# A change to a kernel

A Trainium2 kernel in Tile. Each change is traced through the code before it is run; then its result is given, and at the end why.

## The inputs

From the reference program:

~~~python
D_MODEL = 1024
BATCH = 1
SEQ = 256
DEPTH = 1
GRID_W = 64
CTX_LEN = 256
W_CONV = 1024
CONV_K = 31
W_LRU = 1024
LRU_HEADS = 8
LRU_HEAD_DIM = W_LRU // LRU_HEADS
LRU_CONV_K = 4
LRU_C = 8.0
N_GROUPS = 4
EXPERTS_PER_GROUP = 4
N_EXPERTS = N_GROUPS * EXPERTS_PER_GROUP
TOP_K_IN_GROUP = 2
D_EXPERT = 512
EPS = 1e-6
SPLITS = (W_CONV, 2 * W_CONV, 2 * W_CONV + W_LRU, 2 * W_CONV + 2 * W_LRU, 2 * W_CONV + 2 * W_LRU + D_MODEL)
REC0 = 2 * W_CONV + W_LRU
REC1 = 2 * W_CONV + 2 * W_LRU
IN_COLS = 2 * W_CONV + 2 * W_LRU + 2 * D_MODEL
kernel_name = "hybrid_conformer_rglru_hmoe_prefix_block"
~~~

## The kernel

This version passes the check below. Parts that the changes do not touch are left out, as marked.

~~~python
from contextlib import ExitStack
import concourse.bass as bass
import concourse.tile as tile
from concourse import mybir
from concourse._compat import with_exitstack
F32 = mybir.dt.float32
F32R = mybir.dt.float32r
BF = mybir.dt.bfloat16
I32 = mybir.dt.int32
AF = mybir.ActivationFunctionType
ALU = mybir.AluOpType
AX = mybir.AxisListType
PSUM = bass.MemoryType.PSUM
D = 1024
N = 256
NEXP = 16
FE = 512
EPS = 1e-6
XR0 = 3072
CAP = 64
STATIC = (8, 9, 10, 11)
NB = 15
NT = 8
NS = 2
WARM = (3, 3, 13, 3)
NR = 3
ROW = 96
# ... lines 28 to 31 left out
PLAN = "0:p0 0:w 0:k0 2:a 3:Z 3:b0 3:b1 3:m0 3:m1 4:A00 4:B00 4:F0 5:W0 5:k1 6:k2 8:V 8:m3 8:F1 9:F2 9:g0 9:m2 10:A01 11:W3 13:K0 13:k3 13:F3 14:W1 15:A02 15:X0 15:B01 16:C0 17:K1 17:K2 17:A03 18:K3 19:B02 21:A04 22:p1 23:A05 23:R000 23:U 23:G 24:B03 24:B04 25:R001 25:A06 26:W2 26:R010 28:F6 29:R011 29:F4 29:A07 30:Q00 30:F5 30:E01 30:K4 31:E00 32:F7 32:Q01 32:B05 32:X1 33:K5 34:C1 34:I000 35:K6 35:B06 35:g1 36:K7 37:S000 37:I010 37:A08 38:I001 39:I011 39:N00 40:N01 40:S001 41:S011 42:R100 43:R101 43:B07 43:D0 44:B08 44:A09 44:R110 45:N02 45:R111 45:N03 46:E11 47:N10 47:A10 48:N11 50:S010 50:B09 51:E10 51:A11 51:N12 51:A12 52:B10 53:N13 55:B11 55:Q10 56:I101 56:I100 57:A13 60:T10 61:B12 61:S101 63:Q11 63:S100 64:A14 64:B13 64:I111 65:A15 66:S111 66:I110 67:T11 69:B14 70:S110 71:B15 76:D1 79:T00"
VECS = (("g_mix", 1), ("b_shift", 1), ("b_scale", 1), ("b_half", 5), ("bxr", 1), ("conv_b", 1), ("ln_g", 1), ("ln_b", 1),
        ("lcw", 4), ("lcb", 1), ("lam_f", 1), ("lam_b", 1), ("brf", 1), ("bif", 1), ("brb", 1), ("bib", 1))
VI = {name: sum(n for _, n in VECS[:i]) for i, (name, _) in enumerate(VECS)}
NVEC = sum(n for _, n in VECS)
RANKS = (2, 4, 0, 6, 8)
# ... lines 38 to 40 left out
def hybrid_block(ctx: ExitStack, tc: tile.TileContext, a, out):
    nc = tc.nc
    in_order = [True]
    def io(ins):
        if in_order[0] is True or in_order[0] == ins.ins.engine:
            tc.keep_in_program_order(ins)
        return ins
    V, P, S, T = nc.vector, nc.gpsimd, nc.scalar, nc.tensor
    dma, dma2, dma3 = nc.sync.dma_start, nc.scalar.dma_start, nc.gpsimd.dma_start
    def keep_order(engines, since=0):
        for e in engines:
            before = None
            for ins in nc.cur_bb.bb.instructions[since:]:
                if ins.engine == e.engine:
                    if before is not None:
                        tc.add_manual_dep(ins, before, mybir.DependencyInfo(mybir.DependencyClass.NoSync,
                                                                            mybir.DependencyReason.DATA),
                                          reason="program order")
                    before = ins.name
    def pool(stack, name, side="left", **kw):
        return stack.enter_context(tc.tile_pool(name=name, bufs=1, side=side, **kw))
    cp = pool(ctx, "const")
    bp = pool(ctx, "big")
    wp = pool(ctx, "weights")
    front = ctx.enter_context(ExitStack())
    fp = pool(front, "front")
    ps = ctx.enter_context(tc.tile_pool(name="ps", bufs=1, space=PSUM))
    def big(shape, dt, name):
        return bp.tile(list(shape), dt, name=name, tag="b8", bufs=NB)
    def half(shape, dt=F32, name="t1"):
        return cp.tile(list(shape), dt, name=name, tag="t1", bufs=NS)
    def tmp(shape, dt=F32, name="t2"):
        return cp.tile(list(shape), dt, name=name, tag="t2", bufs=NT)
    def bank(tag, bufs, shape=(128, 512), dt=F32):
        return ps.tile(list(shape), dt, name=tag, tag=tag, bufs=bufs)
    def accum(i):
        return bank(("acca", "accb")[i % 2], 2)
    def misc(shape=(128, 512), dt=F32):
        return bank("misc", 2, shape, dt)
    def side_bank(shape=(128, 512)):
        return bank("side", 2, shape)
    def raw_tile(shape):
        return wp.tile(list(shape), F32, name="raw", tag="raw", bufs=NR)
    def bcast_rows(ap, n):
        return bass.AP(tensor=ap.tensor, offset=ap.offset, ap=[[0, 128], [1, n]])
    def after(ins, event):
        tc.add_manual_dep(ins.ins, event.ins.name,
                          mybir.DependencyInfo(mybir.DependencyClass.NoSync, mybir.DependencyReason.DATA),
                          reason="prefetch order")
    cc = fp.tile([128, 8, 2], F32, name="cc")
    io(dma(cc, a["cond"]))
    vecs = fp.tile([128, 8, NVEC], F32, name="vecs")
    io(dma2(vecs, a["vecs"]))
    xin = big([128, 2, D], F32, "xin")
    xv = a["x"][0].rearrange("(b p) d -> p b d", p=128)
    io(dma(xin, xv))
    jp = tmp([128, 128], I32, name="jp")
    io(P.iota(jp, pattern=[[1, 128]], base=0, channel_multiplier=-1))
    slots0 = cp.tile([128, 129], F32, name="slots0")
    io(P.iota(slots0, pattern=[[1, 129]], base=0, channel_multiplier=0,
           allow_small_or_imprecise_dtypes=True))
    slots = slots0[:, 1:129]
    ident = cp.tile([128, 128], F32, name="ident")
    io(V.tensor_scalar(ident, jp, 0.0, None, op0=ALU.is_equal))
    utri = cp.tile([128, 128], BF, name="utri")
    io(V.tensor_scalar(utri, jp, 0.0, None, op0=ALU.is_gt))
    onesb = cp.tile([128, 128], BF, name="onesb")
    io(V.memset(onesb, 1.0))
    tri4 = cp.tile([128, 4, 4], F32, name="tri4")
    io(V.tensor_tensor(tri4, slots0[:, 0:4, None].to_broadcast([128, 4, 4]),
                       slots0[:, None, 0:4].to_broadcast([128, 4, 4]), op=ALU.is_gt))
    inv = fp.tile([128, 128], F32, name="inv")
    io(V.memset(inv, 1.0 / D))
    bsel = fp.tile([38, 6], F32R, name="bsel")
    io(V.tensor_scalar(bsel, jp[0:38, 0:6], 0.0, None, op0=ALU.is_equal))
    io(V.tensor_scalar(bsel[32:38, :], jp[32:38, 32:38], 0.0, None, op0=ALU.is_equal))
    rsel = fp.tile([128, 4], F32, name="rsel")
    idh = ident.rearrange("p (h i r) -> p h i r", h=2, i=2)
    io(V.tensor_tensor(rsel.rearrange("p (i r) -> p i r", i=2), idh[:, 0, :, 0:2], idh[:, 1, :, 0:2], op=ALU.add))
    th = fp.tile([128, 8, 2], F32, name="th")
    io(S.activation(th, cc, AF.Tanh, scale=0.5))
    sc = fp.tile([128, 8, 32], F32, name="sc")
    io(V.memset(sc, 0.0))
    io(V.scalar_tensor_tensor(th, th, 1.0, cc, op0=ALU.add, op1=ALU.mult))
# ... lines 125 to 127 left out
    def ada_load(n):
        g, k = n // 8 + 1, n % 8
        ada_w[n] = raw_tile([128, 2048])
        dma(ada_w[n], a["w_rows"][g - 1, :, k])
    def ada_step(n):
        g, k = n // 8, n % 8
        if k == 0:
            ada_sum[g] = misc()
        for j in range(4):
            T.matmul(ada_sum[g][32 * j:32 * j + 32, :], sc[:, k], ada_w[n][:, 512 * j:512 * j + 512],
                     start=(k == 0), stop=(k == 7))
    def ada_store(g):
        arow = tmp([128, 512], name="arow")
        S.activation(arow, ada_sum[g], AF.Copy)
        dma(adas[g], arow.rearrange("(j r) c -> j r c", r=32)[:, 0, :])
    wsc, wraw = {}, {}
    def wload(src):
        raw = raw_tile((128, 4, 512))
        io(dma(raw, src))
        return raw
    for s4, c0 in enumerate((1024, 0, 1024, 0)):
        for i in range(2):
            wsc[s4, i] = big([128, 8, 256], F32, "wsc")
            io(dma(wsc[s4, i], a["w_mod"][s4, i]))
        wraw[c0, s4 // 2] = wload(a["w_in"][c0 // 512, s4 // 2])
    MAGIC = 0x5F3759DF
    def rsqrt(m, shape, alloc, e=V):
        y = alloc(shape, "rsy")
        t = alloc(shape, "rst")
        h = alloc(shape, "rsh")
        io(e.tensor_scalar(y.bitcast(I32), m.bitcast(I32), 1, None, op0=ALU.logical_shift_right))
        io(e.tensor_scalar(y.bitcast(I32), y.bitcast(I32), -1, MAGIC, op0=ALU.mult, op1=ALU.add))
        io(e.tensor_scalar(h, m, -0.5, None, op0=ALU.mult))
        n = shape[1]
        for _ in range(3):
            if n == 2:
                for b in range(n):
                    bs = slice(b, b + 1)
                    io(e.scalar_tensor_tensor(t[:, bs], y[:, bs], h[:, bs], y[:, bs], op0=ALU.mult, op1=ALU.mult))
                for b in range(n):
                    bs = slice(b, b + 1)
                    io(e.scalar_tensor_tensor(y[:, bs], t[:, bs], 1.5, y[:, bs], op0=ALU.add, op1=ALU.mult))
            else:
                io(e.tensor_tensor(t, y, y, op=ALU.mult))
                io(e.tensor_tensor(t, t, h, op=ALU.mult))
                io(e.scalar_tensor_tensor(y, t, 1.5, y, op0=ALU.add, op1=ALU.mult))
        return y
    def row_rstd(ssq, name):
        m = cp.tile([128, 2], F32, name=name)
        io(V.tensor_scalar(m, ssq, EPS, None, op0=ALU.add))
        return rsqrt(m, [128, 2], lambda s, n: cp.tile(s, F32, name=name + n))
    xnT = [big([128, 4, 512], F32, f"xnT{i}") for i in range(2)]
    def norm_scaled(si, src):
        xn = big([128, 2, D], F32, "xn")
        ssq = cp.tile([128, 2], F32, name=f"ssq{si}")
        for b in range(2):
            io(S.activation(xn[:, b], src[:, b], AF.Square, scale=1.0 / 32.0, accum_out=ssq[:, b:b + 1]))
        rs = row_rstd(ssq, f"rm{si}")
        for b in range(2):
            io(S.activation(xn[:, b], src[:, b], AF.Copy, scale=rs[:, b:b + 1]))
        return xn
    def norm_turned(si, xn, bs=(0, 1)):
        for b in bs:
            for h in range(2):
                pt = bank("side" if si == 0 and b else "misc", 2, (128, 4, 128))
                for q in range(4):
                    t = 4 * h + q
                    io(T.transpose(pt[:, q, :], xn[:, b, 128 * t:128 * t + 128], ident))
                c0 = 256 * si + 128 * b
                io(V.tensor_copy(xnT[h][:, :, c0:c0 + 128], pt))
# ... lines 198 to 202 left out
    mod = fp.tile([128, 2, 2, 8], F32, name="mod")
    gsc = fp.tile([128, 2, 8], F32, name="gsc")
    def modulate(rr, c0, ts):
        hxs = {}
        for t in ts:
            hxs[t] = tmp([128, 256], name="hxt")
            io(V.tensor_scalar(hxs[t], xnT[t // 4][:, t % 4, c0:c0 + 256], gsc[:, rr, t:t + 1], mod[:, 0, rr, t:t + 1],
                               op0=ALU.mult, op1=ALU.add))
            io(S.activation(hxh[t // 4][:, t % 4, c0:c0 + 256], hxs[t], AF.Copy))
        for t in ts:
            hi, lo = (x[t // 4][:, t % 4, c0:c0 + 256] for x in (hxh, hxl))
            io(V.tensor_tensor(lo, hxs[t], hi.bitcast(F32), op=ALU.subtract))
    def modulation_sums(s4):
        pm = misc((128, 256))
        for i in range(2):
            for k in range(8):
                r = 64 * (k % 2) + 32 * i
                io(T.matmul(pm[r:r + 32, :], sc[:, k], wsc[s4, i][:, k], start=(k < 2), stop=(k > 5)))
        arow = tmp([128, 256], name="arow")
        io(S.copy(arow, pm))
        return arow
    def modulation(s4, arow):
        pa = side_bank((128, 2, 2, 2))
        ts = slice(2 * s4, 2 * s4 + 2)
        for q in range(2):
            io(T.matmul(pa[:, q].rearrange("p i r -> p (i r)"), arow[:, 128 * q:128 * q + 128], rsel,
                        start=True, stop=True))
        io(V.tensor_tensor(mod[:, :, :, ts], pa.rearrange("p q i r -> p i r q"),
                        vecs[:, ts, VI["b_shift"]:VI["b_shift"] + 2].rearrange("p q i -> p i q")[:, :, None].to_broadcast([128, 2, 2, 2]), op=ALU.add))
        io(V.scalar_tensor_tensor(gsc[:, :, ts], mod[:, 1, :, ts], 1.0,
                               vecs[:, None, ts, VI["g_mix"]].to_broadcast([128, 2, 2]), op0=ALU.add, op1=ALU.mult))
        modulate(0, 256, (2 * s4, 2 * s4 + 1))
    def wsplit_half(raw, q):
        w = wp.tile([128, 2, 2, 512], F32R, name="ws", tag="ws", bufs=4)
        src = raw[:, 2 * q:2 * q + 2]
        S.activation(w[:, 0], src, AF.Copy)
        io(V.tensor_tensor(w[:, 1], src, w[:, 0].bitcast(F32), op=ALU.subtract))
        return [(w[:, 0, k], w[:, 1, k]) for k in range(2)]
    def wsplit(raw):
        return wsplit_half(raw, 0) + wsplit_half(raw, 1)
    def mms(ops, start, stop, w=1, paired=False):
        m = len(ops) // 2
        n = [(i, pr) for i in range(len(ops)) for pr in ((0, 0), (0, 1) if w == 0 else (1, 0))] + \
            [(i, (1, 0) if w == 0 else (0, 1)) for i in range(len(ops))]
        first = {i: n.index((i, (0, 0))) for i in range(m)}
        for j, (i, pr) in enumerate(n):
            o, l, r = ops[i]
            ins = io(T.matmul(o, l[pr[0]], r[pr[1]], start=start and first.get(i) == j and not (paired and i % 2),
                              stop=stop and j >= len(n) - m and not (paired and i % 2 == 0)))
        return ins
    last = [None]
    def add_bias(o, bhl, i, stop=False):
        io(T.matmul(o, bsel[:, i:i + 1].to_broadcast([38, 128]), bhl, start=True, stop=stop))
# ... lines 256 to 273 left out
    def tile_of(o, t):
        return o[t // 2][:, 256 * (t % 2):256 * (t % 2) + 256]
    def cut(w, t):
        return [x[:, 128 * t:128 * t + 128] for x in w]
    def hx(kk):
        return [x[kk // 4][:, kk % 4, 256:512] for x in (hxh, hxl)]
    def to_cm(src, alt=False):
        pt = bank("side" if alt else "misc", 2, (128, 4, 128))
        for q in range(4):
            io(T.transpose(pt[:, q, :], src[:, 128 * q:128 * q + 128], ident))
        return pt
    zd = tc.dram_tile([2, 4, 32, 4, 4 * ROW], F32, name="zd")
    z4s, csw, cps = {}, {}, {}
    def conv_fetch(t):
        z4s[t] = big([128, 4 * 4 * ROW], F32, "z4")
        src = zd[t // 4, t % 4].rearrange("c i x -> c (i x)")
        n = 4 * 4 * ROW - 4
        dma3(z4s[t][:, 0:n], bass.AP(tensor=src.tensor, offset=src.offset, ap=[[4 * 4 * ROW, 32], [1, 4], [1, n]]))
    def conv_weights(u):
        csw[u] = big([128, 2, 4, 8, 32], F32, "csw")
        dma(csw[u], a["conv_s"][:, 2 * u:2 * u + 2])
    def conv(t):
        if t % 2 == 0:
            cps[t // 2] = side_bank((128, 2, 256))
        o = cps[t // 2][:, t % 2]
        z = z4s[t].rearrange("p (i r w) -> p i r w", i=4, r=4)
        for m in range(8):
            for i in range(4):
                T.matmul(o[32 * i:32 * i + 32], csw[t // 2][:, t % 2, i, m], z[:, i, :, 4 * m:4 * m + 64],
                         start=(m == 0), stop=(m == 7))
        S.activation(yc[:, t], o, AF.Identity, bias=vec("conv_b", t))
    og = {}
    hb = fp.tile([128, 8, 5], F32, name="hb")
    def glu_tanh(h):
        ths, us = ([tmp([128, 2, 256], name=n) for _ in range(2)] for n in ("th", "us"))
        for t in range(4):
            io(S.activation(ths[t // 2][:, t % 2], tile_of(og[1024 + 512 * h], t), AF.Tanh, scale=0.5,
                            bias=hb[:, 4 * h + t, 1:2]))
        return ths, us
    def glu_half(ts, h):
        for t in range(4):
            io(S.activation(ts[1][t // 2][:, t % 2], tile_of(og[512 * h], t), AF.Identity, scale=0.5,
                            bias=hb[:, 4 * h + t, 0:1]))
    zs = []
    def pads(h):
        zs.append(big([128, 4, 4, ROW], F32, f"zpad{h}"))
        P.memset(zs[h][:, :, :, 0:15], 0.0)
        P.memset(zs[h][:, :, :, 79:ROW], 0.0)
    def glu(h, ts):
        z = zs[h]
        for p in range(2):
            th, us = (x[p].rearrange("p q (r w) -> p q r w", r=4) for x in ts)
            V.scalar_tensor_tensor(z[:, 2 * p:2 * p + 2, :, 15:79], th, 1.0, us, op0=ALU.add, op1=ALU.mult)
        for i in range(4):
            dma3(zd[h, :, :, i].rearrange("t c x -> c t x"), z[32 * i:32 * i + 32].rearrange("c t r w -> c t (r w)"))
    def glu_split(c0, h):
        for q in range(2):
            wglu[c0, 2 * h + q] = wsplit_half(wraw[c0, h], q)
    def glu_product(c0, s4):
        mms([(tile_of(og[c0], t), cut(wglu[c0, s4][k], t), hx(2 * s4 + k)) for k in range(2) for t in range(4)],
            start=(s4 == 0), stop=(s4 == 3), w=0, paired=True)
# ... lines 335 to 337 left out
    def fetch(n):
        if n < 2 * len(cols):
            h, c0 = n % 2, cols[n // 2]
            wraws[n] = wload(a["w_in"][c0 // 512, h])
    def cast(n, q):
        if n < 2 * len(cols):
            wparts[n, q] = wsplit_half(wraws[n], q)
    def product(n, q):
        h, c0 = n % 2, cols[n // 2]
        both = XR0 <= c0 < XR0 + D
        if h + q == 0:
            outs[c0] = [accum(t) for t in range(4 if both else 2)]
        o, w = outs[c0], wparts[n, q]
        ks = [4 * h + 2 * q + k for k in range(2)]
        last[0] = mms([(o[t] if both else tile_of(o, t), cut(w[k % 2], t),
                        (hxh[k // 4][:, k % 4], hxl[k // 4][:, k % 4]) if both else hx(k)) for k in ks for t in range(4)],
                      start=(h + q == 0), stop=(h + q == 2), w=0, paired=not both)
    warm = bank("accb", 2)
    for _ in range(WARM0):
# ... lines 357 to 378 left out
    ct = big([128, 2, D], F32, "ct")
    dma(ct, a["ctx"][0].rearrange("(b p) d -> p b d", p=128))
    fetch(1)
    modulation(3, pms)
    def vec(name, t, off=0):
        i = VI[name] + off
        return vecs[:, t, i:i + 1]
    def c16(name):
        return fp.tile([128, 8, 2], F32, name=name)
# ... lines 388 to 393 left out
        V.scalar_tensor_tensor(ab, mx, 2.0, lam, op0=ALU.mult, op1=ALU.add)
        yield
        V.tensor_scalar(ab, ab, 87.0, None, op0=ALU.min)
# ... lines 397 to 422 left out
        V.tensor_tensor(ee, ee, sx, op=ALU.mult)
        yield
        V.tensor_scalar(zz, ee, 2.0, None, op0=ALU.add)
# ... lines 426 to 428 left out
        V.tensor_tensor(zz, zz, ee, op=ALU.mult)
        yield
        V.tensor_tensor(z2, zz, zz, op=ALU.mult)
# ... lines 432 to 439 left out
        V.tensor_tensor(pol, pol, zz, op=ALU.mult)
        yield
        V.scalar_tensor_tensor(pol, pol, 2.0, mx, op0=ALU.mult, op1=ALU.add)
# ... lines 443 to 445 left out
        V.tensor_scalar(p4, pol, 4.0, None, op0=ALU.mult)
# ... lines 447 to 457 left out
    def some_constants():
        for _ in range(23):
            next(consts, None)
    def router_weights():
        dma(wr, a["w_route"])
        dma(br20, bcast_rows(a["b_route"], 20))
    cns = []
    wex = (a["w_gate"][0], a["w_up"][0], a["w_down"][0])
    PAT = "b" * (sum(L0) + sum(L1)) + "r" * NR + "wwww" + "b" * L2
    groups = [("s", 0, 4)] + [("d", r, 4 if r == 8 else 2) for r in RANKS]
    chunks = []
    for g, (_, _, ne) in enumerate(groups):
# ... lines 470 to 474 left out
    nxt = [0, 0]
    eps = []
    def chunk_tile(m):
        nxt[1] += 1
        kind = PAT[(nxt[1] - 1) % len(PAT)]
        if kind == "b":
            return big([128, m, 2048 // m], F32, "ew")
        tag, bufs = {"r": ("raw", NR), "w": ("ws", 4)}[kind]
        return wp.tile([128, m, 2048 // m], F32, name="ew", tag=tag, bufs=bufs)
    def load_chunk(p, key, i, h, kk, idx=None):
        m = kk // 2
        t = wt[p, key, i, h] = chunk_tile(m)
        if idx is None:
            src = wex[key][STATIC[groups[p][1] + i]].rearrange("(p k) c -> p k c", k=kk)
            return dma(t, src[:, m * h:m * h + m, :])
        return P.indirect_dma_start(out=t.rearrange("p k c -> p (k c)"), out_offset=None,
                                    in_=wex[key].rearrange("e (r k) c -> (e r) (k c)", k=m),
                                    in_offset=bass.IndirectOffsetOnAxis(ap=idx[:, i, h:h + 1], axis=0))
    def next_items():
        pd = eps[0].tile([128, 2, 2], F32, name="pd", tag="pd", bufs=2)
        wd = eps[0].tile([128, 2, 2], F32, name="wd", tag="wd", bufs=2)
        idx = eps[0].tile([128, 2, 2], I32, name="idx", tag="idx", bufs=2)
        for i in range(2):
            m = eps[0].tile([128, 1], F32, name="im", tag="im", bufs=2)
            sel = eps[0].tile([128, 16], F32, name="isel", tag="isel", bufs=2)
            q = eps[0].tile([128, 2, 16], F32, name="iq", tag="iq", bufs=2)
# ... lines 501 to 514 left out
    def load(n, event=None):
        for c in chunks[nxt[0]:nxt[0] + n]:
            kind, r, ne = groups[c[0]]
            ins = load_chunk(*c, idx=None if kind == "s" else idxd[:, r:r + ne])
            if event is not None:
                after(ins, event)
            nxt[0] += 1
    yc = big([128, 8, 256], F32, "yc")
# ... lines 523 to 526 left out
    def gate_weights(g):
        gws[g] = big([128, 2, 2, 4, 128], F32, "gw")
        for d in range(2):
            for m in range(2):
                dma(gws[g][:, d, m], wrec[d][m][4 * g:4 * g + 4].rearrange("h i j -> i h j"))
    def branch_in(g):
        o = outs[XR0 + 512 * g]
        xrs[g] = [tmp([128, 2, 256], name="xr") for _ in range(4)]
        for t in range(4):
            S.activation(xrs[g][t].rearrange("p s n -> p (s n)"), o[t], AF.Identity, bias=vec("bxr", 4 * g + t))
    def branch_conv(g):
        xc = xcs[g] = big([128, 4, 2, 256], F32, "xc")
        for t in range(4):
            ct_ = 4 * g + t
            xr = xrs[g][t]
            S.activation(xc[:, t], xr, AF.Identity, scale=vec("lcw", ct_, 2), bias=vec("lcb", ct_))
            for j, (o0, o1) in ((0, (2, 256)), (1, (1, 256)), (3, (0, 255))):
                xo = xc[:, t, :, o0:o1]
                V.scalar_tensor_tensor(xo, xr[:, :, o0 + j - 2:o1 + j - 2], vec("lcw", ct_, j), xo,
                                       op0=ALU.mult, op1=ALU.add)
    def gate_product(g, d, m, t, dst):
        o1 = side_bank()
        T.matmul(o1, gws[g][:, d, m, t], xcs[g][:, t].rearrange("p s n -> p (s n)"), start=True, stop=True)
        i = VI["brf"] + 2 * d + m
        S.activation(dst, o1, AF.Sigmoid, bias=vecs[:, 4 * g + t, i:i + 1])
    def decay(g, d, ts):
        if 0 in ts:
            las[g, d] = big([128, 4, 512], F32, "la")
            lts[g, d] = big([128, 4, 512], F32, "lt")
        la, lt = las[g, d], lts[g, d]
        for t in ts:
            gate_product(g, d, 0, t, la[:, t])
            S.activation(lt[:, t], la[:, t], AF.Tanh, scale=p4[:, 4 * g + t, d:d + 1])
    def exps(g, d):
        for t in range(4):
            la = las[g, d][:, t]
            S.activation(la, la, AF.Exp, scale=n8[:, 4 * g + t, d:d + 1])
    def roots(g, d):
        S.activation(lts[g, d], lts[g, d], AF.Sqrt)
    def drive(g, d, ts):
        la, lt, xc = las[g, d], lts[g, d], xcs[g]
        for t in ts:
            sg = tmp([128, 512])
            gate_product(g, d, 1, t, sg)
            V.tensor_tensor(sg, sg, xc[:, t].rearrange("p s n -> p (s n)"), op=ALU.mult)
            V.scalar_tensor_tensor(lt[:, t], la[:, t], 1.0, lt[:, t], op0=ALU.add, op1=ALU.mult)
            V.tensor_tensor(lt[:, t], lt[:, t], sg, op=ALU.mult)
# ... lines 574 to 590 left out
    def gelu(h, part):
# ... lines 592 to 594 left out
        for p in range(2):
            y, q2 = gel[h][0][p], gel[h][1][p]
            if part == 0:
                for t in range(2 * p, 2 * p + 2):
                    S.activation(y[:, 256 * (t % 2):256 * (t % 2) + 256], tile_of(oy, t), AF.Identity, scale=0.5,
                                 bias=hb[:, 4 * h + t, 2:3])
                S.activation(q2, y, AF.Square)
# ... lines 602 to 604 left out
            if part == 2:
                S.activation(q2, q2, AF.Tanh, scale=2 * 0.7978845608028654)
            if part == 3:
                V.scalar_tensor_tensor(gT[:, 4 * h + 2 * p:4 * h + 2 * p + 2].rearrange("p t n -> p (t n)"), q2, 1.0, y,
                                       op0=ALU.add, op1=ALU.mult)
    def gate_end(i, h):
        if i not in tg:
            tg[i] = big([128, 8, 256], F32, f"tga{i}")
        for t in range(4):
            S.activation(tg[i][:, 4 * h + t], tile_of(outs[4096 + 1024 * i + 512 * h], t), AF.Tanh, scale=0.5,
                         bias=hb[:, 4 * h + t, 3 + i:4 + i])
    gates = {}
    def glu1(part):
        if part == 0:
            gates[1] = glu_tanh(1)
        elif part == 1:
            glu_half(gates[1], 1)
        else:
            glu(1, gates[1])
    parts = ((0, 1), (2, 3))
    actions = {
        "V": lambda: glu1(0), "U": lambda: glu1(1), "G": lambda: glu1(2), "Z": lambda: glu(0, gs),
        "X": branch_in, "C": branch_conv, "E": exps, "Q": roots, "N": gelu, "T": gate_end,
        "R": lambda g, d, i: decay(g, d, parts[i]), "I": lambda g, d, i: drive(g, d, parts[i]),
        "S": lambda g, d, i: scan(g, d, parts[i]),
        "F": conv_fetch, "W": conv_weights, "K": conv,
        "a": lambda: cns.append(norm_scaled(0, ct)), "b": lambda b: norm_turned(0, cns[0], (b,)),
        "m": lambda t: modulate(1, 0, (2 * t, 2 * t + 1)), "p": pads, "g": gate_weights, "k": lambda i: some_constants(),
        "w": router_weights, "A": lambda *n: ada_load(int("%d%d" % n)), "B": lambda *n: ada_step(int("%d%d" % n)),
        "D": ada_store}
    todo = {}
    for where, what in (w.split(":") for w in PLAN.split()):
        todo.setdefault(int(where), []).append((actions[what[0]], [int(x) for x in what[1:]]))
    def do(n, i):
        for f, args in todo.get(4 * n + i, ()):
            f(*args)
    wr = cp.tile([128, 8, 20], F32, name="wr")
    br20 = cp.tile([128, 20], F32, name="br20")
# ... lines 643 to 663 left out
    for t in range(0, 8, 2):
        S.activation(mh[:, t:t + 2], prods[t // 2], AF.Copy)
        P.tensor_tensor(ml[:, t:t + 2], prods[t // 2], mh[:, t:t + 2].bitcast(F32), op=ALU.subtract)
    xt = big([128, 2, D], F32, "xt")
    after(dma(xt, xv), last[0])
    ev_hx = last[0]
    load(sum(L0), ev_hx)
# ... lines 671 to 680 left out
    lm = tmp([128, 256], name="lm")
    V.tensor_scalar(lm, pvr, EPS, None, op0=ALU.add)
    ly = rsqrt(lm, [128, 256], lambda s, n: tmp(s, name=n))
    ah = big([128, 8, 256], F32R, "ah")
    al = big([128, 8, 256], F32R, "al")
    for t in range(8):
        V.tensor_tensor(yc[:, t], yc[:, t], ly, op=ALU.mult)
        w2 = tmp([128, 256])
        S.activation(w2, yc[:, t], AF.Identity, scale=lnh[:, t, 0:1], bias=lnh[:, t, 1:2])
        t2 = tmp([128, 256])
        S.activation(t2, w2, AF.Tanh)
        V.scalar_tensor_tensor(t2, t2, 1.0, w2, op0=ALU.add, op1=ALU.mult)
        S.activation(ah[:, t], t2, AF.Copy)
        P.tensor_tensor(al[:, t], t2, ah[:, t].bitcast(F32), op=ALU.subtract)
    mg = tg[1]
    def pair(x, p):
        return x[:, 2 * p:2 * p + 2].rearrange("p t n -> p (t n)")
# ... lines 698 to 706 left out
    gt2 = cp.tile([128, D], F32, name="gt2")
    rows6, brow6, gain6 = (tmp([6, 512], name=n) for n in ("rows6", "brow6", "gain6"))
    V.memset(gain6, 1.0)
    after(dma(gain6[4:6], a["g_ffn"][0].rearrange("(h c) -> h c", c=512)), ev_pb)
    bada = a["b_ada"][0, 2048:6144]
    for i, r in enumerate((0, 3, 2)):
        for dst, src in ((brow6, bada), (rows6, adv)):
            after(dma(dst[2 * i:2 * i + 2], src[1024 * r:1024 * r + 1024].rearrange("(h c) -> h c", c=512)), ev_pb)
    one6 = cp.tile([6, 1], F32, name="one6")
    V.tensor_tensor(one6, ident[0:6, 4:5], ident[0:6, 5:6], op=ALU.add)
    V.tensor_tensor(rows6, rows6, brow6, op=ALU.add)
    V.scalar_tensor_tensor(rows6, rows6, one6, gain6, op0=ALU.add, op1=ALU.mult)
    bhl = tmp([38, 512], F32R, name="bhl")
    V.tensor_scalar(bhl, slots0[0:38, 0:1].to_broadcast([38, 512]), 0.0, None, op0=ALU.mult)
    S.activation(bhl[0:6, :], rows6, AF.Copy)
    V.tensor_tensor(bhl[32:38, :], rows6, bhl[0:6, :].bitcast(F32), op=ALU.subtract)
    for i, dst in enumerate((gt1, gt2, sc2)):
        for h in range(2):
            po = side_bank()
            add_bias(po, bhl, 2 * i + h, True)
            S.activation(dst[:, 512 * h:512 * h + 512], po, AF.Copy)
    gf8 = cp.tile([8, 128], F32, name="gf8")
    after(dma(gf8, a["g_final"].rearrange("(k c) -> k c", c=128)), ev_pb)
    sh8 = cp.tile([128, 8], F32, name="sh8")
    shb = cp.tile([128, 8], F32, name="shb")
    for dst, src in ((shb, bada), (sh8, adv)):
        after(dma(dst, src[1024:2048].rearrange("(p k) -> p k", k=8)), ev_pb)
    V.tensor_tensor(sh8, sh8, shb, op=ALU.add)
    shk = tmp([8, 128], name="shk")
    shkb = tmp([8, 128], name="shkb")
    for dst, src in ((shkb, bada), (shk, adv)):
        after(dma(dst, src[1024:2048].rearrange("(k p) -> k p", p=128)), ev_pb)
    V.tensor_tensor(shk, shk, shkb, op=ALU.add)
    psh = side_bank((128, 8))
    T.transpose(psh, shk, ident[0:8, 0:8])
    shT = cp.tile([128, 8], F32, name="shT")
# ... lines 743 to 746 left out
    V.tensor_tensor(br20, br20, psr, op=ALU.add)
    gh = big([128, 8, 256], F32R, "gh")
    gl = big([128, 8, 256], F32R, "gl")
    for h in range(2):
        oa = project((ah, al), a["w_pa"], 512 * h)
        load(L1[3 + h], last[0])
        for p in range(2 * h, 2 * h + 2):
            t2 = tmp([128, 512])
            V.scalar_tensor_tensor(t2, pair(tg[0], p), 1.0, oa[p % 2], op0=ALU.add, op1=ALU.mult)
            V.tensor_tensor(pair(mg, p), pair(mg, p), t2, op=ALU.add)
            S.activation(pair(gh, p), pair(mg, p), AF.Copy, scale=0.5)
            V.scalar_tensor_tensor(pair(gl, p), pair(mg, p), 0.5, pair(gh, p).bitcast(F32), op0=ALU.mult, op1=ALU.subtract)
    ssq2 = cp.tile([128, 2, 2], F32, name="ssq2")
    xsh = big([128, 2, 8, 128], F32R, "xsh")
    xsl = big([128, 2, 8, 128], F32R, "xsl")
    lg20 = cp.tile([128, 2, 20], F32, name="lg20")
    def stay_warm(n):
        t = accum(1)
        for _ in range(n):
            pin(T.matmul(t, xsh[:, 0, 0, 0:1].to_broadcast([128, 128]), xsh[:, 0, :, 0:64], start=True, stop=True))
    def low_part(b, h, e=V):
        ps_ = slice(64 * h, 64 * h + 64)
        return e.tensor_tensor(xsl[:, b, :, ps_], xks[b, h].rearrange("t (p k) -> t k p", k=8), xsh[:, b, :, ps_].bitcast(F32), op=ALU.subtract)
    plg = [None, None]
# ... lines 771 to 773 left out
    def turn(b, h):
        xsT = tmp([128, 4, 128], name="xsT")
        pin(S.activation(xsT, pts.pop((b, h)), AF.Copy))
        return xsT
    def logits(b, h, xsT):
        for k in range(4 * h, 4 * h + 4):
            pin(T.matmul(plg[b], xsT[:, k % 4], wr[:, k], start=(k == 0), stop=(k == 7)))
    def high_part(b, h):
        return S.activation(xsh[:, b, :, 64 * h:64 * h + 64], xks[b, h].rearrange("t (p k) -> t k p", k=8), AF.Copy)
    def turn_first():
        for b in range(2):
            pts[b, 0] = to_cm(xks[b, 0])
    def logits_first():
        for b in range(2):
            plg[b] = side_bank((128, 20))
            logits(b, 0, turn(b, 0))
    in_order[0] = T.engine
    for h in range(2):
        hs = slice(512 * h, 512 * h + 512)
        oo = project((gh, gl), a["w_o"], 512 * h, turned=False, between=(turn_first, logits_first) if h else None)
        for b in range(2):
            t2 = tmp([128, 512])
            fix = pin if h else lambda ins: ins
            fix(V.tensor_tensor(t2, oo[b], gt1[:, hs], op=ALU.mult))
            fix(V.tensor_tensor(xt[:, b, hs], xt[:, b, hs], t2, op=ALU.add))
            xks[b, h] = xs = tmp([128, 512], name="xs")
            x_ins = fix(V.tensor_tensor(xs, xt[:, b, hs], sc2[:, hs], op=ALU.mult))
            fix(S.activation(t2, xt[:, b, hs], AF.Square, scale=1.0 / 32.0, accum_out=ssq2[:, b, h:h + 1]))
            if h:
                pts[b, h] = to_cm(xs)
# ... lines 804 to 816 left out
    ep = pool(ctx, "experts")
    eps.append(ep)
    load(NR + 4)
    rp = pool(front, "route", side="right")
    C2 = 2 * CAP
    ms2 = cp.tile([128, 2], F32, name="ms2")
    after(V.scalar_tensor_tensor(ms2, ssq2[:, :, 0], EPS, ssq2[:, :, 1], op0=ALU.add, op1=ALU.add), x_ins)
    r2 = rsqrt(ms2, [128, 2], lambda s, n: cp.tile(s, F32, name="r2" + n))
    r2s = [r2[:, b:b + 1] for b in range(2)]
    for b in range(2):
        V.scalar_tensor_tensor(lg20[:, b], plg[b], r2s[b], br20, op0=ALU.mult, op1=ALU.add)
    def small(shape, name, dt=F32):
        return rp.tile([128] + shape, dt, name=name)
    def onehot(dst, at, n, first=False):
        m = at.shape[2]
        for b in range(2):
            ins = V.tensor_tensor(dst[:, b].rearrange("t (e s) -> t e s", s=n),
                                  slots[:, None, 0:n].to_broadcast([128, m, n]),
                                  at[:, b, :, None].to_broadcast([128, m, n]), op=ALU.is_equal)
            if first:
                pin(ins)
    gathered_at = [None]
    fixed = [False]
    def fix(ins):
        return pin(ins) if fixed[0] else ins
    def gather(dst, sg, ns, kb, first=False):
        pr = side_bank((128, ns))
# ... lines 844 to 846 left out
        if first:
            pin(S.activation(rb, pr, AF.Copy))
        else:
            V.tensor_copy(rb, pr)
        terms = [(src, b) for src in (xsh, xsl) for b in range(2)]
        for k0 in range(0, 8, kb):
            pt = bank("accb", 2, (128, kb, ns)) if first and k0 // kb % 2 else misc((128, kb, ns))
            ks = range(k0, k0 + kb)
            for i, k in [(i, k) for i in range(4) for k in ks] if first else [(i, k) for k in ks for i in range(4)]:
                src, b = terms[i]
                fix(T.matmul(pt[:, k - k0], src[:, b, k, :], sg[:, b], start=(i == 0 and not (first and k > k0)),
                             stop=(i == 3 and not (first and k < ks[-1]))))
            gathered_at[0] = V.tensor_tensor(dst[:, k0:k0 + kb], pt, rb[:, None].to_broadcast([128, kb, ns]), op=ALU.mult)
            for k in range(k0, k0 + kb):
                S.activation(dst[:, k], dst[:, k], AF.Identity, bias=sh8[:, k:k + 1])
    def slots_of(*parts, first=False):
        ns = sum(n * at.shape[2] for at, n in parts)
        sg = tmp([128, 2, ns], F32R, name="sg")
        c = 0
        for at, n in parts:
            onehot(sg[:, :, c:c + n * at.shape[2]], at, n, first)
            c += n * at.shape[2]
        return sg
    def gathered(sg, first=False):
        ns = sg.shape[2]
        hg = big([128, 8, ns], F32, "hg")
        gather(hg, sg, ns, 512 // ns, first)
        return sg, hg
# ... lines 875 to 881 left out
    pin(V.tensor_tensor(rk, rk, eq, op=ALU.add))
    place = small([10, 4], "place")
    pin(V.tensor_reduce(place, rk, op=ALU.add, axis=AX.X))
# ... lines 885 to 901 left out
    pos = ep.tile([128, 2, 16], F32, name="pos")
# ... lines 903 to 910 left out
    after(V.tensor_reduce(gmx, gl4, op=ALU.max, axis=AX.X), gathered_at[0])
    gd = small([2, 4], "gd")
    V.tensor_tensor(gd, gl4, gmx[:, :, None].to_broadcast([128, 2, 4]), op=ALU.subtract)
    S.activation(gd, gd, AF.Tanh, scale=-0.5)
    V.tensor_scalar(gd, gd, 1.0, None, op0=ALU.add)
    V.reciprocal(gd, gd)
    pg = small([2], "pg")
    V.tensor_reduce(pg, gd, op=ALU.add, axis=AX.X)
    V.tensor_scalar(pg, pg, 2.0, -4.0, op0=ALU.mult, op1=ALU.add)
    V.reciprocal(pg, pg)
    V.tensor_scalar(pg, pg, 0.25, None, op0=ALU.mult)
# ... lines 922 to 926 left out
    V.tensor_reduce(dd, es, op=ALU.add, axis=AX.X)
    S.activation(dd, dd, AF.Tanh, scale=-0.5)
    V.tensor_tensor(sgn, sgn, dd[:, :, :, None].to_broadcast(e44), op=ALU.mult)
    V.tensor_tensor(sgn, two[:, :, 1:5], sgn, op=ALU.subtract)
    gp = small([2, 4], "gp")
    V.tensor_tensor(gp, goh, pg[:, :, None].to_broadcast([128, 2, 4]), op=ALU.mult)
    w16 = ep.tile([128, 2, 16], F32, name="w16")
    V.tensor_tensor(w16.rearrange("t b (g e) -> t b g e", g=4), sgn, gp[:, :, :, None].to_broadcast(e44), op=ALU.mult)
    iota16 = ep.tile([128, 16], F32, name="iota16")
    P.iota(iota16, pattern=[[1, 16]], base=-16, channel_multiplier=0, allow_small_or_imprecise_dtypes=True)
    row0 = ep.tile([128, 2], F32, name="row0")
    P.iota(row0, pattern=[[1, 2]], base=4096, channel_multiplier=2, allow_small_or_imprecise_dtypes=True)
    def rows12(m):
        return m[:, None].to_broadcast([128, 12, 16])
# ... lines 941 to 948 left out
    V.tensor_reduce(rank, gr, op=ALU.add, axis=AX.X)
# ... lines 950 to 955 left out
    idxd = ep.tile([128, 12, 2], I32, name="idxd")
    V.scalar_tensor_tensor(idxd, ids[:, :, None].to_broadcast([128, 12, 2]), 256.0,
                           row0[:, None].to_broadcast([128, 12, 2]), op0=ALU.mult, op1=ALU.add)
    posd = ep.tile([128, 2, 14], F32, name="posd")
    wd12 = ep.tile([128, 2, 12], F32, name="wd12")
    selb = sel[:, None].to_broadcast([128, 2, 12, 16])
    for src, dsts in ((pos, ((posd[:, :, 0:2], 0), (posd[:, :, 4:14], 2))), (w16, ((wd12, 0),))):
        V.tensor_tensor(sq, selb, src[:, :, None].to_broadcast([128, 2, 12, 16]), op=ALU.mult)
        for dst, r in dsts:
            V.tensor_reduce(dst, sq[:, :, r:r + dst.shape[2]], op=ALU.add, axis=AX.X)
    V.tensor_scalar(posd[:, :, 2:4], posd[:, :, 0:2], -float(CAP), None, op0=ALU.add)
    done = small([16], "done")
    V.tensor_scalar(done, rank, 2.0, float(CAP), op0=ALU.is_lt, op1=ALU.mult)
    V.tensor_scalar(done, done, float(CAP), None, op0=ALU.add)
    few = small([16], "few")
    V.tensor_scalar(few, rank, 8.0, -float(CAP // 2), op0=ALU.is_ge, op1=ALU.mult)
    V.tensor_tensor(done, done, few, op=ALU.add)
    rem = ep.tile([128, 16], F32, name="rem")
    V.tensor_tensor(rem, pc[:, 2], done, op=ALU.subtract)
    posl = ep.tile([128, 2, 16], F32, name="posl")
    V.tensor_tensor(posl, pos, done[:, None].to_broadcast([128, 2, 16]), op=ALU.subtract)
    more = small([4, 16], "more")
    for j in range(4):
        V.tensor_scalar(more[:, j], rem, float(CAP * j), None, op0=ALU.is_gt)
    cf = small([1], "cf")
    V.tensor_reduce(cf, more.rearrange("t j e -> t (j e)"), op=ALU.add, axis=AX.X)
    cint = ep.tile([128, 1], I32, name="cint")
    V.tensor_copy(cint, cf)
    front.close()
    load(L2)
    gfin = pool(ctx, "late").tile([128, D], F32, name="gfin")
    def count(i):
        return nc.values_load(cint[0:1, i:i + 1], min_val=0, max_val=N)
    def to_slots(st, sg):
        pst = misc((128, 2, 128))
        for b in range(2):
            fix(T.transpose(pst[:, b, :], sg[:, b].bitcast(F32), ident))
        V.tensor_copy(st, pst)
    def swiglu(t1, ac, g, u, n):
        S.activation(t1[:n], g, AF.Tanh, scale=0.5)
        V.scalar_tensor_tensor(t1[:n], t1[:n], 1.0, g, op0=ALU.add, op1=ALU.mult)
        V.tensor_tensor(ac[:n].rearrange("s k p -> s p k"), t1[:n].rearrange("s (p k) -> s p k", k=4),
                        u.rearrange("s (p k) -> s p k", k=4), op=ALU.mult)
    def scatter(od, st, ws, sums):
        steps = []
        for c in range(2):
            yv = tmp([128, 512], name="yv")
            V.scalar_tensor_tensor(yv, od[c], ws, gt2[:, 512 * c:512 * c + 512], op0=ALU.mult, op1=ALU.mult)
            if sums:
                ops = [(st.bitcast(F32), yv)]
            else:
                yh, yl = (tmp([128, 512], F32R, name=n) for n in ("yh", "yl"))
                S.activation(yh, yv, AF.Copy)
                V.tensor_tensor(yl, yv, yh.bitcast(F32), op=ALU.subtract)
                ops = [(st, yh), (st, yl)]
            steps.append((c, ops, sums))
        return steps
    def add(c, ops, sums):
        cs = slice(512 * c, 512 * c + 512)
        for b in range(2):
            po = side_bank()
            for i, (s_, y) in enumerate(ops):
                fix(T.matmul(po, s_[:, b, :], y, start=(i == 0), stop=(i == len(ops) - 1)))
            V.tensor_tensor(xt[:, b, cs], xt[:, b, cs], po, op=ALU.add)
            if sums:
                square(b, c)
    left = []
    def add_left(n):
        for _ in range(min(n, len(left))):
            add(*left.pop(0))
    ssq3 = cp.tile([128, 2, 2], F32, name="ssq3")
    def square(b, h):
        t2 = tmp([128, 512])
        S.activation(t2, xt[:, b, 512 * h:512 * h + 512], AF.Square, scale=1.0 / 32.0, accum_out=ssq3[:, b, h:h + 1])
    def up(p, ne, key, sls, o, at=()):
        n = 128 // ne
        for k in range(8):
            for j, sl in enumerate(sls):
                for i in range(ne):
                    fix(T.matmul(o[j][n * i:n * i + n, :], sl(i, k), wt[p, key, i, k // 4][:, k % 4, :],
                                 start=(k == 0), stop=(k == 7)))
            if k % 4 == 3 and p < 8:
                load(ne)
            if k in at:
                add_left(1)
    def down(p, ne, at, od, final=True):
        n = 128 // ne
        for h in range(2):
            for c in range(2):
                for k in (2 * h, 2 * h + 1):
                    for i in range(ne):
                        fix(T.matmul(od[c][n * i:n * i + n, :], at[:, k, n * i:n * i + n],
                                     wt[p, 2, i, h][:, k % 2, 512 * c:512 * c + 512], start=(k == 0), stop=(k == 3)))
                if 2 * h + c > 0:
                    add_left(1)
            if final and p < 8:
                load(ne)
    def turned(ac, n):
        pt = misc((128, 4, 128))
        for q in range(4):
            fix(T.transpose(pt[:, q, :n], ac[:n, q, :], ident[:n, :n]))
        return pt[:, :, :n]
    def slot_weights(sg, w):
        ne = w.shape[2]
        n = 128 // ne
        ws = eps[0].tile([128, 1], F32, name="ws", tag="ws", bufs=3)
        pw = side_bank((128, ne))
        for b in range(2):
            fix(T.matmul(pw, sg[:, b].bitcast(F32), w[:, b], start=(b == 0), stop=(b == 1)))
        for i in range(ne):
            V.tensor_copy(ws[n * i:n * i + n], pw[n * i:n * i + n, i:i + 1])
        return ws
    def run(p, ne, sls, places, at=()):
        og, ou = ([bank(t, 2) for t in places] for _ in range(2))
        up(p, ne, 0, sls, og, at)
        up(p, ne, 1, sls, ou)
        acs = []
        for g, u in zip(og, ou):
            t1, ac = tmp([128, 512], name="t1"), tmp([128, 4, 128], name="ac")
            swiglu(t1, ac, g, u, 128)
            acs.append(ac)
        return acs
    def finish(p, ne, ac, sg, w, place, final=True, sums=False):
        st = half([128, 2, 128], F32R, name="st")
        to_slots(st, sg)
        ws = slot_weights(sg, w)
        at = tmp([128, 4, 128], name="at")
        S.activation(at, turned(ac, 128), AF.Copy)
        od = [bank(place, 2) for _ in range(2)]
        down(p, ne, at, od, final)
        left.extend(scatter(od, st, ws, sums))
    def columns(hg, e0, step, n):
        return lambda i, k: hg[:, k, e0 + step * i:e0 + step * i + n]
    def extra_pair():
        pd, wd, idx = next_items()
        sg, hg = gathered(slots_of((pd, C2)))
        s2 = tmp([128, 2, 2, CAP], F32R, name="s2")
        V.tensor_copy(s2, sg.rearrange("t b (i s) -> t b i s", i=2)[:, :, :, 0:CAP].bitcast(F32))
        s2 = s2.rearrange("t b i s -> t b (i s)")
        nxt[1] = sum(L0) + sum(L1)
        for c in chunks[24:36]:
            load_chunk(8, *c[1:], idx=idx)
        finish(8, 2, run(8, 2, [columns(hg, 0, C2, CAP)], ["acca"])[0], s2, wd, "accb", sums=True)
        add_left(2)
    free, places_of = ["acca", "accb"], []
    for p, (kind, r, _) in enumerate(groups):
        two = (kind, r) == ("d", 0)
        next_two = p + 1 < len(groups) and groups[p + 1][0:2] == ("d", 0)
        if two:
            places_of.append((["acca", "accb"], ["accb", "acca"]))
            free = ["accb", "acca"]
        else:
            places_of.append((free[0:1], ["misc" if next_two else free[1]]))
    def group(p, parts):
        kind, r, ne = groups[p]
        w = (wst if kind == "s" else wd12)[:, :, r:r + ne]
        first, later = places_of[p]
        acs = run(p, ne, [columns(hg, c, 128 // ne, 128 // ne) for _, hg, c in parts], first,
                  (1, 2) if len(parts) > 1 else (2, 5))
        def rest():
            for j, (sg, _, c) in enumerate(parts):
                finish(p, ne, acs[j], sg[:, :, c:c + 128], w, later[j], j == len(parts) - 1,
                       p + 1 == len(groups) and j == len(parts) - 1)
        return rest
    wst = w16[:, :, STATIC[0]:STATIC[0] + 4]
    places = {0: ((posd[:, :, 0:4], CAP),),
              2: ((posd[:, :, 4:8], CAP),),
              6: ((posd[:, :, 8:10], CAP), (posd[:, :, 10:14], CAP // 2))}
    slot_of = {("s", 0): ("s", 0), ("d", 0): (0, 0), ("d", 2): (2, 0), ("d", 4): (2, C2),
               ("d", 6): (6, 0), ("d", 8): (6, C2)}
    made = {"s": qs}
    ready = {}
    def slots_for(p):
        key = slot_of[groups[p][0:2]][0]
        if key not in made:
            ready[key] = slots_of(*places[key])
    def parts_of(p):
        kind, r, _ = groups[p]
        key, c = slot_of[kind, r]
        if key not in made:
            made[key] = gathered(ready[key])
        return [(*made[key], x) for x in ((0, C2) if (kind, r) == ("d", 0) else (c,))]
    def gains():
        for h in range(2):
            pg_ = side_bank()
            for k in range(4):
                fix(T.matmul(pg_[:, 128 * k:128 * k + 128], ident[0:8, 4 * h + k:4 * h + k + 1].to_broadcast([8, 128]),
                             gf8, start=True, stop=True))
            S.activation(gfin[:, 512 * h:512 * h + 512], pg_, AF.Copy)
    parts = parts_of(0)
    for p in range(len(groups)):
        if p + 1 < len(groups):
            slots_for(p + 1)
        then = group(p, parts)
        if p + 1 == len(groups):
            gains()
        else:
            parts = parts_of(p + 1)
        then()
    add_left(2)
    fixed[0] = False
    with tc.If(count(0) > 0):
        extra_pair()
        with tc.If(count(0) > 2):
            extra_pair()
            with tc.If(count(0) > 4):
                extra_pair()
                with tc.If(count(0) > 6):
                    extra_pair()
                    with tc.If(count(0) > 8):
                        extra_pair()
    ms3 = cp.tile([128, 2], F32, name="ms3")
    V.scalar_tensor_tensor(ms3, ssq3[:, :, 0], EPS, ssq3[:, :, 1], op0=ALU.add, op1=ALU.add)
    ov_ = out[0].rearrange("(b p) d -> p b d", p=128)
    xg = [tmp([128, 512], name="xg") for _ in range(4)]
    for h in range(2):
        hs = slice(512 * h, 512 * h + 512)
        P.tensor_tensor(xg[h], xt[:, 0, hs], gfin[:, hs], op=ALU.mult)
    r3 = rsqrt(ms3, [128, 2], lambda s, n: cp.tile(s, F32, name="r3" + n))
    for h in range(2):
        hs = slice(512 * h, 512 * h + 512)
        V.scalar_tensor_tensor(xg[2 + h], xt[:, 1, hs], r3[:, 1:2], gfin[:, hs], op0=ALU.mult, op1=ALU.mult)
        dma(ov_[:, 1, hs], xg[2 + h])
        S.activation(xg[h], xg[h], AF.Copy, scale=r3[:, 0:1])
        dma2(ov_[:, 0, hs], xg[h])
_INS = ["x", "ctx", "b_ada", "w_r_f", "w_i_f", "w_r_b", "w_i_b", "g_ffn",
        "w_gate", "w_up", "w_down", "g_final"]
def kernel(**inputs):
    import numpy as _np
    import concourse.bacc as _bacc
    from concourse.bass_utils import run_bass_kernel_spmd as _run
    nc = _bacc.Bacc("TRN2", target_bir_lowering=False, num_devices=1)
    arrays, aps = {}, {}
    for name in _INS:
        v = _np.ascontiguousarray(inputs[name])
        arrays[f"in_{name}_dram"] = v
        aps[name] = nc.dram_tensor(f"in_{name}_dram", v.shape, mybir.dt.from_np(v.dtype), kind="ExternalInput").ap()
    cw = _np.zeros((32, 4, 8, 4, 8, 32), _np.float32)
    taps = _np.zeros((32, D), _np.float32)
    taps[:31] = inputs["conv_w"][0]
    taps = taps.reshape(8, 4, 8, 4, 32)
    for c in range(32):
        cw[c, :, :, :, :, c] = taps[..., c].transpose(1, 2, 3, 0)
    cw = cw.reshape(128, 8, 4, 8, 32)
    arrays["in_conv_s_dram"] = cw
    aps["conv_s"] = nc.dram_tensor("in_conv_s_dram", cw.shape, F32, kind="ExternalInput").ap()
    by_name = dict(g_mix=inputs["g_mix"][0], b_shift=inputs["b_ada"][0, 0:D], b_scale=inputs["b_ada"][0, D:2 * D],
                   b_half=[inputs["b_in"][0, i:i + D] for i in (0, D, 2 * D, 4 * D, 5 * D)],
                   bxr=inputs["b_in"][0, XR0:XR0 + D], conv_b=inputs["conv_b"][0], ln_g=inputs["ln_g"][0],
                   ln_b=inputs["ln_b"][0], lcw=inputs["lru_conv_w"][0], lcb=inputs["lru_conv_b"][0],
                   lam_f=inputs["lam_f"][0], lam_b=inputs["lam_b"][0], brf=inputs["b_r_f"][0], bif=inputs["b_i_f"][0],
                   brb=inputs["b_r_b"][0], bib=inputs["b_i_b"][0])
    vs = _np.concatenate([_np.asarray(by_name[k]).reshape(n, D) for k, n in VECS])
    route = _np.concatenate([inputs["w_grp"][0], inputs["w_er"][0]], 1)
    blocks = {k: inputs[k][0].reshape(2, 4, 128, -1, 512).transpose(3, 0, 2, 1, 4) for k in ("w_in", "w_pa", "w_pb", "w_o")}
    ada = inputs["w_ada"][0].reshape(128, 8, 6 * D)
    for name, v in (*blocks.items(),
                    ("w_mod", ada[:, :, 0:2 * D].reshape(128, 8, 2, 4, 256).transpose(3, 2, 0, 1, 4)),
                    ("w_rows", ada[:, :, 2 * D:].reshape(128, 8, 2, 2 * D).transpose(2, 0, 1, 3)),
                    ("vecs", vs.reshape(NVEC, 8, 128).transpose(2, 1, 0)),
                    ("cond", _np.stack([inputs["c"][0], inputs["c_ctx"]], 1).reshape(128, 8, 2)),
                    ("w_route", route.reshape(8, 128, 20).transpose(1, 0, 2)),
                    ("b_route", _np.concatenate([inputs["b_grp"][0], inputs["b_er"][0]]))):
        arrays[f"in_{name}_dram"] = v = _np.ascontiguousarray(v)
        aps[name] = nc.dram_tensor(f"in_{name}_dram", v.shape, F32, kind="ExternalInput").ap()
    out = nc.dram_tensor("out_0_dram", (1, N, D), F32, kind="ExternalOutput").ap()
    with tile.TileContext(nc, schedule_with_timeline_sim=True) as tc:
        hybrid_block(tc, aps, out)
    r = _run(nc, [arrays], core_ids=[0])
    return r.results[0]["out_0_dram"]
~~~

## The check

Each version is built for the chip and then run in the instruction-level simulator with its race detector on. The run must end, and the outputs must be finite and agree with the reference within bounds. A version can fail by a data race, a semaphore race, a deadlock, NaN or inf, wrong values, a read of memory that it has not written, or a refusal by the build. The simulator fills memory that was never written with NaN and refuses most reads of bytes that still belong to an earlier tile. Tile gives a tile its slot at its first write; tiles of one tag take their slots in the order in which the code first writes them, while other ready work may be reordered; a deadlock over slots is found when the kernel is built.

## Change 1, to the kernel above

~~~diff
--- before.py
+++ after.py
@@ -1154,6 +1154,26 @@
         then()
     add_left(2)
     fixed[0] = False
+    ov_ = out[0].rearrange("(b p) d -> p b d", p=128)
+    def final_norm():
+        xg = [[tmp([128, 512], name="xg") for _ in range(2)] for _ in range(2)]
+        ms3 = eps[0].tile([128, 2], F32, name="ms3", tag="ms3", bufs=2)
+        V.tensor_tensor(xg[0][0], xt[:, 0, 0:512], gfin[:, 0:512], op=ALU.mult)
+        V.scalar_tensor_tensor(ms3, ssq3[:, :, 0], EPS, ssq3[:, :, 1], op0=ALU.add, op1=ALU.add)
+        r3 = rsqrt(ms3, [128, 2], lambda s, n: eps[0].tile(s, F32, name="r3" + n, tag="r3" + n, bufs=2))
+        S.activation(xg[0][0], xg[0][0], AF.Copy, scale=r3[:, 0:1])
+        for b, h in ((0, 0), (1, 0), (1, 1), (0, 1)):
+            hs = slice(512 * h, 512 * h + 512)
+            if b + h:
+                V.scalar_tensor_tensor(xg[b][h], xt[:, b, hs], r3[:, b:b + 1], gfin[:, hs], op0=ALU.mult, op1=ALU.mult)
+            ins = dma(ov_[:, b, hs], xg[b][h])
+            if (b, h) in written:
+                tc.add_manual_dep(ins.ins, written[b, h].ins.name,
+                                  mybir.DependencyInfo(mybir.DependencyClass.Sync, mybir.DependencyReason.DATA),
+                                  reason="rows written again")
+            written[b, h] = ins
+    written = {}
+    final_norm()
     with tc.If(count(0) > 0):
         extra_pair()
         with tc.If(count(0) > 2):
@@ -1164,20 +1184,7 @@
                     extra_pair()
                     with tc.If(count(0) > 8):
                         extra_pair()
-    ms3 = cp.tile([128, 2], F32, name="ms3")
-    V.scalar_tensor_tensor(ms3, ssq3[:, :, 0], EPS, ssq3[:, :, 1], op0=ALU.add, op1=ALU.add)
-    ov_ = out[0].rearrange("(b p) d -> p b d", p=128)
-    xg = [tmp([128, 512], name="xg") for _ in range(4)]
-    for h in range(2):
-        hs = slice(512 * h, 512 * h + 512)
-        P.tensor_tensor(xg[h], xt[:, 0, hs], gfin[:, hs], op=ALU.mult)
-    r3 = rsqrt(ms3, [128, 2], lambda s, n: cp.tile(s, F32, name="r3" + n))
-    for h in range(2):
-        hs = slice(512 * h, 512 * h + 512)
-        V.scalar_tensor_tensor(xg[2 + h], xt[:, 1, hs], r3[:, 1:2], gfin[:, hs], op0=ALU.mult, op1=ALU.mult)
-        dma(ov_[:, 1, hs], xg[2 + h])
-        S.activation(xg[h], xg[h], AF.Copy, scale=r3[:, 0:1])
-        dma2(ov_[:, 0, hs], xg[h])
+        final_norm()
 _INS = ["x", "ctx", "b_ada", "w_r_f", "w_i_f", "w_r_b", "w_i_b", "g_ffn",
         "w_gate", "w_up", "w_down", "g_final"]
 def kernel(**inputs):
~~~

### Trace

1. The hunks in order.
 - Hunk 1, before the `tc.If` chain: moves the `ov_` view up and adds `final_norm()`. It uses four `xg` tiles of tag `t2` (8 slots, [128,512] F32 = 2 KiB), tags `ms3`, `r3rsy`, `r3rst`, `r3rsh` in the `experts` pool with `bufs=2`, reads of `xt`, `ssq3`, `gfin`, and four DMAs on the SP queue into `out`. It also adds the `written` dictionary and one unconditional call.
 - Hunk 2: removes the old tail (its four `cp` tiles, two GpSimd multiplies, the Scalar-queue DMAs) and calls `final_norm()` at 8 spaces, so inside the outer `with tc.If(count(0) > 0):` and after the nested blocks.
 - No PSUM bank and no hand-written semaphore is touched.

2. Python names and values at the first call. `written = {}` is bound after the `def` but before `final_norm()`, so the closure finds it. `eps[0]` is `ep`, from `eps.append(ep)`, opened on `ctx`; `front.close()` does not close it. `gfin` comes from the `late` pool on `ctx`. `EPS`, `rsqrt`, `V`, `S` and `dma` are all in scope. `rsqrt` calls `alloc(shape, "rsy")`, and the lambda accepts `(s, n)`. Nothing is unbound.

3. Is `ssq3` fully written before the first call, when no extra pair has run? `square(b, c)` runs only where `sums` is true. In `group`, `finish` gets `sums = p + 1 == len(groups) and j == len(parts) - 1`. `groups` has 1 + 5 = 6 entries, so p = 5 qualifies: ("d", 8, 4), with one part. `scatter` gives two steps, c = 0 and 1, both with `sums` True; `add` loops b = 0, 1. That writes ssq3[:,0,0], [:,1,0], [:,0,1] and [:,1,1]. Are both steps drained? `add_left(2)` stands right before the new code. If an older group's steps still stood in `left`, it could fall short: p = 5's `up` has `at=(2, 5)` on its first matrix, and `down` drains up to three more before the final `extend`. The p = 4 steps (2) are therefore gone by then, and `left` holds exactly p = 5's two. All four columns are written.

4. Is `gfin` written before the first read? `gains()` runs in the loop at p + 1 = 6, before `then()`. Its h = 0 and 1 activations write columns 0:512 and 512:1024. Both precede `final_norm()` in the code, and Tile records the read-after-write. Closed.

5. Trip through `final_norm`, first call. `V.tensor_tensor(xg[0][0], xt[:, 0, 0:512], gfin[:, 0:512], ...)` fills tile (0,0) before scaling. `ms3` becomes (ssq3[:,:,0] + EPS) + ssq3[:,:,1], shape [128,2]. `rsqrt` takes the n == 2 branch, with [128,1] scalar operands y and h. `S.activation(xg[0][0], ..., scale=r3[:, 0:1])` scales in place.
 Loop trips:
 - (0,0): `b + h` is 0, so no Vector multiply; the DMA writes ov_[:,0,0:512].
 - (1,0): xt[:,1,0:512] * r3[:,1] * gfin[:,0:512], then DMA.
 - (1,1): columns 512:1024 of b = 1.
 - (0,1): b = 0, columns 512:1024, scalar r3[:,0:1].
 Each of four disjoint blocks is written once, so 128 × 2 × 1024 elements are covered. The arithmetic equals the removed tail, apart from multiplication order in three blocks at most.

6. Operand legality. Every new Vector operand is SBUF and starts at partition 0, so two SBUF inputs share a quadrant. The form `scalar_tensor_tensor(out, in0, [128,1], in1)` is legal. The DMAs are SBUF to DRAM with no cast, issued from SP, which the Trainium skill's DMA page allows as a plain HWDGE store. The removed GpSimd multiplies leave no hand-made wait behind.

7. Does tag `t2` run out? Slots are taken at first write: (0,0), (1,0), (1,1), (0,1), four out of 8. Earlier holders, such as the last `square` scratch and the `yv` tiles, have their last accesses earlier in the code. In the taken branch, `extra_pair` needs `t2` slots and must wait for the four stores to release theirs; those stores depend on Vector and Scalar work that precedes the If. The second `xg` set comes after all extra pairs. No cycle forms. The `ms3` and `r3*` tags get one tile per call, two calls traced, two slots each; the first `r3` is not read by the second call.

8. Space. Four tags × 2 slots of 8 bytes, padded to 32, add 256 bytes per partition in `experts`; the four removed `cp` tiles give back 128. Net growth is about 128 bytes. Several allocations fall in omitted lines, so a total cannot be formed.

9. The control path in the taken branch. `final_norm()` is traced once inside the outer If, after the innermost one. Whether one or five extra pairs execute, it runs once. If `count(0)` is 0, the first output stands and `xt` is unchanged, so it is final. If it is above 0, `extra_pair` adds to `xt` through `add`, where `sums=True` reruns `square`; `add_left(2)` drains both c. The new `ssq3` and `xt` are then current for the second norm.

10. Could `extra_pair` overwrite `xt` or `ssq3` while the first norm still reads them? `V.tensor_tensor(xt[:, b, cs], ...)` is a write after the reads in trips (0,0) to (0,1), and both tensors are tiles, so Tile's access history orders them. The stores read `xg`, not `xt`, so `xt` may change while they drain. Closed.

11. Two writes to the same DRAM rows: can the second store overtake the first? Both are issued on SP, but the Trainium skill's DMA page says that DMAs on one queue are not ordered in their writes, and that a wait on the completion semaphore is required. On the second call `(b, h) in written` is true for all four keys, and `tc.add_manual_dep(ins.ins, written[b, h].ins.name, ... DependencyClass.Sync ...)` asks for a synchronised edge. Its direction matches `after`: the later instruction first, the earlier name second. The class is `Sync`, unlike the `NoSync` in `after`, so it is not mere issue order. The keys pair identical blocks: (0,0) with (0,0), through to (0,1).

12. Does that edge survive the If boundary? An edge from inside the If to an instruction before it has the same shape as the `xt` and slot dependencies that `extra_pair` already needs. The waiting engine is SP, inside the branch; the increment is outside and unconditional, so it always arrives. SP stores inside a branch are new, since the extra pairs load through `P.indirect_dma_start`; Tile generates the semaphores for both kinds. Nothing in the code shows an unbalanced wait.

13. Are there readers of `out`, `xg` or `r3` after the If? The old tail is gone entirely, so the kernel ends after the block. No stale name remains.

14. Omitted lines: the bodies of `next_items`, parts of `gather` and of `project` are unseen, but none is altered. The riskiest new access is the second store to `ov_[:, b, hs]` inside the If, and the `DependencyClass.Sync` edge closes it. Values, slots and first writes all close; the remaining doubt is how the builder carries that manual edge into a conditional block. The forecast is that the version passes.

Verdict before the run: it passes the check (chance of passing: 77 in 100).

### Result

The version passed the check. It also gave the right result on a Trainium2 chip.

## Why change 1 passed

A near version deadlocked:

~~~text
DeadlockException: Deadlock detected!
Tile hg_5501 (needed by I-5462, BassTileConditionalBlock from kernel.py::1175) is waiting for a slot of tag 'b8' of pool 'big' (bufs=15); only 4 of that tag's slots are held (by xg_5166, xsh_3426, xsl_3427, xt_2733), but this control-flow block can't start until as many are free as its body uses.
If the tiles on a line above must be live at the same time, raise bufs= for their tag or give some of them another tag.
  line 1228, in kernel: with tile.TileContext(nc, schedule_with_timeline_sim=True) as tc:
~~~

From that version to this one:

~~~diff
--- before.py
+++ after.py
@@ -1156,18 +1156,22 @@
     fixed[0] = False
     ov_ = out[0].rearrange("(b p) d -> p b d", p=128)
-    xg = big([128, 2, D], F32, "xg")
-    ms3 = cp.tile([128, 2], F32, name="ms3")
-    tiles3 = {}
-    def small3(shape, n):
-        if n not in tiles3:
-            tiles3[n] = cp.tile(shape, F32, name="r3" + n)
-        return tiles3[n]
     def final_norm():
-        V.tensor_tensor(xg[:, 0, 0:512], xt[:, 0, 0:512], gfin[:, 0:512], op=ALU.mult)
+        xg = [[tmp([128, 512], name="xg") for _ in range(2)] for _ in range(2)]
+        ms3 = eps[0].tile([128, 2], F32, name="ms3", tag="ms3", bufs=2)
+        V.tensor_tensor(xg[0][0], xt[:, 0, 0:512], gfin[:, 0:512], op=ALU.mult)
         V.scalar_tensor_tensor(ms3, ssq3[:, :, 0], EPS, ssq3[:, :, 1], op0=ALU.add, op1=ALU.add)
-        r3 = rsqrt(ms3, [128, 2], small3)
-        S.activation(xg[:, 0, 0:512], xg[:, 0, 0:512], AF.Copy, scale=r3[:, 0:1])
-        for b, hs in ((1, slice(0, 512)), (1, slice(512, 1024)), (0, slice(512, 1024))):
-            V.scalar_tensor_tensor(xg[:, b, hs], xt[:, b, hs], r3[:, b:b + 1], gfin[:, hs], op0=ALU.mult, op1=ALU.mult)
+        r3 = rsqrt(ms3, [128, 2], lambda s, n: eps[0].tile(s, F32, name="r3" + n, tag="r3" + n, bufs=2))
+        S.activation(xg[0][0], xg[0][0], AF.Copy, scale=r3[:, 0:1])
+        for b, h in ((0, 0), (1, 0), (1, 1), (0, 1)):
+            hs = slice(512 * h, 512 * h + 512)
+            if b + h:
+                V.scalar_tensor_tensor(xg[b][h], xt[:, b, hs], r3[:, b:b + 1], gfin[:, hs], op0=ALU.mult, op1=ALU.mult)
+            ins = dma(ov_[:, b, hs], xg[b][h])
+            if (b, h) in written:
+                tc.add_manual_dep(ins.ins, written[b, h].ins.name,
+                                  mybir.DependencyInfo(mybir.DependencyClass.Sync, mybir.DependencyReason.DATA),
+                                  reason="rows written again")
+            written[b, h] = ins
+    written = {}
     final_norm()
     with tc.If(count(0) > 0):
@@ -1182,7 +1186,4 @@
                         extra_pair()
         final_norm()
-    for b, h in ((0, 0), (1, 0), (1, 1), (0, 1)):
-        hs = slice(512 * h, 512 * h + 512)
-        dma(ov_[:, b, hs], xg[:, b, hs])
 _INS = ["x", "ctx", "b_ada", "w_r_f", "w_i_f", "w_r_b", "w_i_b", "g_ffn",
         "w_gate", "w_up", "w_down", "g_final"]
~~~

The easiest place to break is the entry of the nested `with tc.If(count(0) > 2):`, line 1175 of the near version. The rule comes from the message: the block "can't start until as many are free as its body uses", so a tile that is live across an If but not used in its body takes a slot from the whole body.

The near version wrote `xg = big([128, 2, D], F32, "xg")` before the outer If, rewrote it inside that If but after the nested one, and read it after the outer If in `dma(ov_[:, b, hs], xg[:, b, hs])`. It could not be released. With `xsh`, `xsl` and `xt` it held 4 of 15 `b8` slots, leaving 11, and the build refused.

This version makes each set with `tmp`, tag `t2` (8 slots). The `dma(ov_[:, b, hs], xg[b][h])` in the same call is each tile's last reader, so the first four can be released before the block and the second four live only inside it. `b8` then has `xsh`, `xsl` and `xt` held, leaving 12, which likely just covers the body.

Storing inside `final_norm` writes the rows of `out` twice when the branch is taken. The DMA page says that one queue does not order two writes; the `DependencyClass.Sync` edge through `written` orders them. A version without that edge was not run.

The trace in hindsight. One detail is false: step 5 calls `y` a [128,1] scalar operand in `rsqrt`, but there `y` is a tensor input of `scalar_tensor_tensor` and only `h` is passed as the scalar; nothing turned on it. Steps 7 and 11 carried the forecast: step 7 found four of eight `t2` slots, released by the stores, and step 11 matched each second store to its earlier partner by a `Sync` edge. The recounts hold: six groups, four `ssq3` columns, 256 bytes added and 128 given back. Step 7 argued from ordinary slot waits and never counted what the whole conditional block needs of `b8`, the limit that stopped the near version. The accepted build settles the question of step 12, left as a doubt in step 14, whether the edge can be carried into the If. Step 14 left the unseen parts of `next_items`, `gather` and `project` as unaltered, and no finding rested on them.

To carry over. When work is repeated inside a Tile `If`, check, for that block and each one nested in it, which tiles are live across it (first written before it and read after it) but not used in it: each holds its tag's slot while the block waits for the slots its body uses. When the result is stored both before and inside the block, check that a completion-ordered edge joins the two stores.
